# A change to a kernel

A Trainium2 kernel in raw Bass. Each change is traced through the code before it is run; then its result is given, and at the end why.

## The inputs

From the reference program:

~~~python
D_MODEL = 1024
BATCH = 1
SEQ = 1024
DEPTH = 2
N_HEADS_A = 8
HEAD_DIM_A = 64
ROT_DIM = HEAD_DIM_A // 4
ROPE_THETA = 500000.0
DILATED_BRANCHES = ((128, 1), (512, 4), (2048, 16))
N_HEADS_B = 4
DV_B = 128
DK_B = DV_B // 2
GATE_RANK = 16
GATE_TAU = 16.0
GLA_CHUNK = 64
D_SGU = D_MODEL
N_GROUPS_C = 8
GROUP_C = D_SGU // N_GROUPS_C
SGU_CHUNK = 128
D_FF = 2816
CONV_W = 3
A_WIDTH = N_HEADS_A * HEAD_DIM_A
B_QK = N_HEADS_B * DK_B
B_V = N_HEADS_B * DV_B
AB_SPLITS = (A_WIDTH, A_WIDTH, A_WIDTH, B_QK, B_QK, B_V, B_V, GATE_RANK)
W_IN_AB = 3 * A_WIDTH + 2 * B_QK + 2 * B_V + GATE_RANK
NEG = -1e30
EPS = 1e-6
kernel_name = 'hybrid_dilated_gla_sgu_convffn'
_drawn_inputs = setup_inputs
def setup_inputs(seed: int = 0) -> dict:
    key = jax.random.key(seed)
    ks = jax.random.split(key, 24)
    f32 = jnp.float32
    n_even = (DEPTH + 1) // 2
    n_odd = DEPTH // 2
    out_scale = (2 * DEPTH) ** -0.5
    def normal(k, shape, scale):
        return jax.random.normal(k, shape, f32) * scale
    def gain(k, shape):
        return 1.0 + 0.02 * jax.random.normal(k, shape, f32)
    x = normal(ks[0], (BATCH, SEQ, D_MODEL), 1.0)
    positions = (jnp.arange(SEQ, dtype=jnp.int32)[None, :]
                 + jax.random.randint(ks[1], (BATCH, 1), 0, 4096, dtype=jnp.int32))
    return {
        'x': x,
        'positions': positions,
        'norm_mix': gain(ks[2], (DEPTH, D_MODEL)),
        'norm_ffn': gain(ks[3], (DEPTH, D_MODEL)),
        'w_in_ab': normal(ks[4], (n_even, D_MODEL, W_IN_AB), D_MODEL ** -0.5),
        'w_gate_up': normal(ks[5], (n_even, GATE_RANK, B_QK), GATE_RANK ** -0.5),
        'b_gate_up': normal(ks[6], (n_even, B_QK), 0.1),
        'g_out_b': gain(ks[7], (n_even, DV_B)),
        'w_out_ab': normal(ks[8], (n_even, D_MODEL, D_MODEL), D_MODEL ** -0.5 * out_scale),
        'w_in_c': normal(ks[9], (n_odd, D_MODEL, 2 * D_SGU), D_MODEL ** -0.5),
        'g_sgu': gain(ks[10], (n_odd, D_SGU)),
        'w_spatial': normal(ks[11], (n_odd, N_GROUPS_C, SGU_CHUNK, SGU_CHUNK), SGU_CHUNK ** -0.5),
        'b_spatial': 1.0 + normal(ks[12], (n_odd, N_GROUPS_C, SGU_CHUNK), 0.05),
        'w_out_c': normal(ks[13], (n_odd, D_SGU, D_MODEL), D_SGU ** -0.5 * out_scale),
        'w_up': normal(ks[14], (DEPTH, D_MODEL, 2 * D_FF), D_MODEL ** -0.5),
        'conv_w': normal(ks[15], (DEPTH, CONV_W, 2 * D_FF), CONV_W ** -0.5),
        'conv_b': normal(ks[16], (DEPTH, 2 * D_FF), 0.01),
        'w_down': normal(ks[17], (DEPTH, D_FF, D_MODEL), D_FF ** -0.5 * out_scale),
        'norm_final': gain(ks[18], (D_MODEL,)),
    }
def setup_inputs(seed=0):
    import zlib
    import numpy as np
    out = dict(_drawn_inputs(seed))
    spreads = {}
    factors = {'norm_mix': 4.26,
     'norm_ffn': 5.096,
     'b_gate_up': 5.397,
     'g_out_b': 8.0,
     'g_sgu': 8.0,
     'b_spatial': 3.925,
     'conv_b': 8.0,
     'norm_final': 2.896}
    for name, (base, spread) in spreads.items():
        noise = np.random.default_rng([zlib.crc32(name.encode()), seed]).standard_normal(out[name].shape)
        drawn = base * np.exp(spread * noise) if base else spread * noise
        out[name] = jnp.asarray(drawn.astype(out[name].dtype))
    for name, factor in factors.items():
        out[name] = (out[name] * factor).astype(out[name].dtype)
    return out
~~~

## The kernel

This version passes the check below. Parts that the changes do not touch are left out, as marked.

~~~python
from collections import namedtuple
from contextlib import ExitStack
import numpy as np
import concourse.bass as bass
from concourse import mybir
F32 = mybir.dt.float32
F32R = mybir.dt.float32r
I32 = mybir.dt.int32
U32 = mybir.dt.uint32
ALU = mybir.AluOpType
ACT = mybir.ActivationFunctionType
P = 128
D = 1024
S = 1024
HALF = 512
# ... lines 16 to 63 left out
def build(nc, xT, pos, consts, logmul, gains, wgu, bgu, wgl, w_in, w_out, w_u, w_v, w_outc, wsT, bsp,
          w_up, w_dn, conv, outT):
    with ExitStack() as ctx:
        arena = -(-nc.sbuf_base // 64) * 64
        def sb(name, kb, shape, dt=F32):
            return nc.alloc_sbuf_tensor_at(name, shape, dt, offset=arena + int(kb * 1024))
        def sem(name):
            return ctx.enter_context(nc.semaphore(name))
        act_hi = sb("act_hi", 0, [P, KT, S], F32R)
        act_lo = sb("act_lo", 32, [P, KT, S], F32R)
        w_hi = sb("w_hi", 64, [P, 4, 1024], F32R)
        w_lo = sb("w_lo", 80, [P, 4, 1024], F32R)
        w_raw = sb("w_raw", 96, [P, 2, 1024])
        x = sb("x", 104, [P, KT, S])
        rstd = sb("rstd", 168, [P, S])
        sq = sb("sq", 172, [P, 2, S])
        acc = sb("acc", 180, [P, S])
        cst = sb("cst", 200, [P, C_N])
        gain = sb("gain", 202.25, [P, G_N])
        ones = sb("ones", 202.5, [P, P])
        cw = sb("cw", 203, [P, 2, 2 * FT, 4])
        tiny = sb("tiny", 204.5, [P, 64])
        carry = sb("carry", 204.75, [P, 4])
        t_hi = sb("t_hi", 136, [P, 4, 4, HALF], F32R)
        t12_lo = sb("t12_lo", 184, [P, 2, 4, HALF], F32R)
        t34_lo = sb("t34_lo", 104, [P, 4, 2, HALF], F32R)
        t12_raw = sb("t12_raw", 184, [P, 2, 4, HALF])
        t34_raw = [sb("t34_raw0", 72, [P, 2, HALF]), sb("t34_raw1", 88, [P, 2, HALF]), sb("t34_raw2", 76, [P, 2, HALF]),
                   sb("t34_raw3", 104, [P, 2, HALF])]
        xg_top = sb("xg_top", 92, [P, S])
        xg_low = [rstd, rstd, rstd, sb("xg_low3", 120, [P, S])]
        w_sum1 = sb("w_sum1", 128, [P, 4, HALF])
        w_sum = sb("w_sum", 2, [P, 4, 2 * S])[:, :, 0:HALF]
        snap = sb("snap", 34, [P, 3, 2 * S])[:, :, 0:HALF]
        fz = sb("fz", 172, [P, 2, S])
        fs = sb("fs", 180, [P, S])
        gst = sb("gst", 120, [P, 2, S])
        w_pair = [w_raw, sb("w_raw2", 128, [P, 2, S])]
        d_early = [sb(f"d_early{i}", 8 * i, [P, 2, HALF]) for i in range(4)]
        d_ring = [sb(f"d_ring{i}", kb, [P, 2, HALF]) for i, kb in enumerate((44, 48, 52, 56, 168, 172, 176, 180))]
        chain_a = sb("chain_a", 60, [P, NBLK, 2, HALF])
        chain_b = sb("chain_b", 0, [P, NBLK, 2, HALF])
        d_hi = sb("d_hi", 136, [P, 6, 2, HALF], F32R)
        d_lo = [sb(f"d_lo{i}", kb, [P, 2, HALF], F32R) for i, kb in enumerate((184, 188, 192, 196, 160, 164))]
        x_dram = [nc.dram_tensor(f"x_kept{i}", (KT, P, S), F32).ap() for i in range(2)]
        g_dram = [nc.dram_tensor(f"g_kept{i}", (FT, P, S), F32).ap() for i in range(2)]
        oT = sb("oT", 136, [P, KT, S])
        vs = sb("vs", 136, [P, KT, ST, P])
        cz = sb("cz", 184, [P, 2, S])
        bspb = sb("bspb", 192, [P, KT * P])
        wst = sb("wst", 196, [P, KT, P])
        ropeC = sb("ropeC", 184, [P, S])
        ropeS = sb("ropeS", 188, [P, S])
        lmul = sb("lmul", 192, [P, S])
        glT = sb("glT", 196, [P, S])
        scr = [104 + 4 * i for i in range(8)]
        b_k = [sb("b_k0", 88, [P, S]), sb("b_k1", scr[0], [P, S])]
        b_q = [sb("b_q0", 92, [P, S]), sb("b_q1", scr[1], [P, S])]
        b_cum, b_e = sb("b_cum", scr[2], [P, S]), sb("b_e", scr[3], [P, S])
        b_kd, b_qe = sb("b_kd", scr[4], [P, S]), sb("b_qe", scr[5], [P, S])
        b_vn = sb("b_vn", scr[6], [P, ST, 2 * P])
        b_la = sb("b_la", 72, [P, ST, P])
        b_kdn = sb("b_kdn", 76, [P, ST, P])
        b_vt = sb("b_vt", 136, [P, 2, S])
        b_st = sb("b_st", 144, [P, NCH, P])
        b_att = sb("b_att", 172, [P, S])
        b_v = sb("b_v", 180, [P, S])
# ... lines 131 to 144 stand in the diff
        pos_i = sb("pos_i", 164, [P, S], I32)
        r_a, r_n, r_r = sb("r_a", 176, [P, S]), sb("r_n", 160, [P, S]), sb("r_r", 164, [P, S])
        ident = cst[:, C_ID:C_ID + P]
        ps = ctx.enter_context(nc.psum_tensor("ps", [P, 8, HALF], F32))
        def slot2(r):
            b = 2 * (r % 4)
            return ps[:, b:b + 2, :].rearrange("p b n -> p (b n)")
        s_cst = sem("gains_loaded")
        s_tab = sem("tables_loaded")
        s_wglr = sem("w_gl_loaded")
        s_cmx = sem("mixer_c_constants_loaded")
        s_x = [sem(f"x_loaded{k}") for k in range(KT)]
        s_wdma = [sem("w_loaded0"), sem("w_loaded1")]
        s_wsplit = sem("w_split")
        s_whi = sem("w_hi_done")
        s_proj = sem("projected")
        s_out = sem("out_stored")
        s_setup = sem("setup_done")
        s_preload = sem("copy_function_loaded")
        Count = namedtuple("Count", "sem first")
        def past(count, n):
            return count.sem, count.first + n
        PER_NORM = {"sq": KT, "acc": KT - 1, "hi": KT, "lo": KT, "sum": 1, "var": 3, "ln": 1, "exp": 1, "rstd": 1}
        Norm = namedtuple("Norm", ("col", *PER_NORM))
        norm_sems = {name: sem("norm_" + name) for name in PER_NORM}
        BY_TILE = ("sq", "acc", "hi", "lo")
        norms = [Norm(col, *(Count(norm_sems[name], (n - (n > 2 and name in BY_TILE)) * per) for name, per in PER_NORM.items()))
                 for n, col in enumerate((G_MIX0, G_FFN0, G_MIX1, G_FFN1, G_FIN))]
        N_B = 0
        N_A = N_B + 6 * NBP
        N_WO = N_A + 3 * NHP
        N_F0 = N_WO + KT
        N_V = N_F0
        N_CU = N_V + 8
        N_WOC = N_CU + KT
        N_F1 = N_WOC + KT
        s_wgl = sem("w_gl_split")
        class Bsem:
            def __init__(self):
                self.ready = sem("b_result_ready")
                self.free = sem("b_result_taken")
                self.silu = sem("b_silu")
                self.gl = sem("b_gl_projected")
                self.glt = sem("b_gl_taken")
                self.min = sem("b_min")
                self.e = sem("b_exp_ln")
                self.la = sem("b_log_decay")
                self.dec = sem("b_decay_steps")
                self.state = sem("b_state")
                self.zero = sem("b_scores_zeroed")
                self.osq = [sem("b_out0_squared"), sem("b_out1_squared")]
                self.oe = [sem("b_out0_ln_exp"), sem("b_out1_ln_exp")]
                self.o = [sem("b_out0_steps"), sem("b_out1_steps")]
        B = Bsem()
        class Asem:
            def __init__(self):
                self.half = sem("a_first_half_projected")
                self.vt = sem("a_v_transposed")
                self.free = sem("a_proj_taken")
# ... lines 204 to 215 left out
        A = Asem()
# ... lines 217 to 310 left out
        class Csem:
            def __init__(self):
# ... lines 313 to 322 left out
                self.free = sem("c_result_taken")
# ... lines 324 to 358 left out
        def _(sp):
# ... lines 360 to 386 left out
            def ffn(F, layer, base, prev):
                def pair(p, s_free, count):
# ... lines 389 to 424 left out
                pair(0, s_wsplit, base)
                for m in range(KT):
                    sp.wait_ge(prev.added, m + 1)
                    sp.dma_start(x_dram[layer][m], x[:, m, :]).then_inc(s_x[m], 16)
                    if m == KT - 2:
                        pair(1, *past(F.wlo, 2))
                pair(2, *past(F.wlo, lows(1, GC)))
                for p in range(FT - 2):
                    if p + 3 < FT:
                        pair(p + 3, *past(F.wlo, lows(p + 1, GD)))
# ... lines 435 to 475 left out
        def _(pool):
            def split(parity, loaded, slot, done, *free):
                pool.wait_ge(s_wdma[parity], loaded)
                for s_free, count in free:
# ... lines 480 to 485 left out
            def plain(n, slot, *free):
                split(n % 2, 16 * (n // 2 + 1), slot, n + 2, *free)
            def looped(n0, i, per, slot, *free):
                split(n0 % 2, i * (8 * per) + 16 * (n0 // 2 + 1), slot, i * per + (n0 + 2), *free)
# ... lines 490 to 576 left out
        def b_out(kind, bp, a=0):
            slot = B_SEQ[b_index(kind, bp, a)][3]
            return ps[:, 2 * slot:2 * slot + 2, :].rearrange("p b n -> p (b n)")
# ... lines 580 to 583 left out
        def b_taken(n):
# ... lines 585 to 587 left out
            return B.free, sum(r[0] != "kv" for r in B_SEQ[:n + 1])
# ... lines 589 to 595 left out
        V0, V1, T0, T1, K0, Q0, K1, Q1 = range(8)
# ... lines 597 to 621 left out
        def _(pe):
# ... lines 623 to 665 left out
            def gate(bp):
# ... lines 667 to 669 left out
                for st in range(ST):
                    ins = pe.matmul(b_out("g", bp)[:, st * P:(st + 1) * P], glT[0:49, st * P:(st + 1) * P],
                                    wgu_sb[0:49, bp * P:(bp + 1) * P], start=True, stop=True)
                ins.then_inc(B.ready, 1)
            def cumulate(bp):
                slot_free("cum", bp)
                pe.wait_ge(B.la, bp + 1)
                for st in range(ST):
                    ins = pe.matmul(b_out("cum", bp)[:, st * P:(st + 1) * P], b_la[:, st, :], cst[:, C_U:C_U + P],
                                    start=True, stop=True)
                ins.then_inc(B.ready, 1)
            def kd_transposes(bp):
                slot_free("kd", bp)
                pe.wait_ge(B.dec, 6 * bp + 2)
                for st in range(ST):
                    ins = pe.transpose(b_out("kd", bp)[:, st * P:(st + 1) * P], b_kd[:, st * P:(st + 1) * P], ident)
                ins.then_inc(B.ready, 1)
            def bv_transposes(bp, h):
                slot_free("vt", bp, h)
                pe.wait_ge(*b_taken(b_index("v", bp, h)))
                for st in range(ST):
                    ins = pe.transpose(b_out("vt", bp, h)[:, st * P:(st + 1) * P], b_vt[:, h, st * P:(st + 1) * P], ident)
# ... lines 692 to 702 left out
            def chunk_scores(bp):
# ... lines 704 to 706 left out
                for st in range(ST):
                    cols = slice(st * P, (st + 1) * P)
                    for h in range(2):
# ... lines 710 to 712 left out
                        if st == ST - 1:
                            ins.then_inc(B.ready, 1)
            def chunk_out(bp):
# ... lines 716 to 719 left out
                for st in range(ST):
                    for h in range(2):
                        pe.matmul(b_out("o", bp, h)[:, st * P:(st + 1) * P], b_vn[:, st, h * P:(h + 1) * P],
                                  (b_att if h == 0 else b_cum)[:, st * P:(st + 1) * P],
                                  start=True, stop=True, skip_group_check=True)
                    for n in (2 * st, 2 * st + 1):
# ... lines 726 to 740 left out
            for k in range(KT + 1):
                if k < KT:
                    gl = ps[0:48, 2:4, :].rearrange("p b n -> p (b n)")
# ... lines 744 to 750 left out
                    if k < KT - 1:
                        with_high(False)
                    pe.wait_ge(*past(norms[0].lo, k + 1))
                    for h in range(2):
                        cols = slice(h * HALF, (h + 1) * HALF)
                        pe.matmul(gl[0:16, cols], wgl_both[:, k, 0:16], act_lo[:, k, cols], start=False, stop=False,
                                  skip_group_check=True)
                    if k == KT - 1:
                        ins = with_high(True)
                    if k == KT - 1:
                        ins.then_inc(B.gl, 1)
                if k == 1:
                    pe.wait_ge(s_wsplit, N_B + 1)
                if k >= 1:
                    wcols = slice((k - 1) * P, k * P)
                    ins = cross(b_out("k", 0), act_hi[:, k - 1, :], act_lo[:, k - 1, :], w_hi[:, 0, wcols],
                                w_lo[:, 0, wcols], k - 1, k == 1, k == KT)
            ins.then_inc(s_proj, 1)
            b_project("q", 0, 0, 5)
            pe.wait_ge(*past(norms[0].var, 1))
            b_project("v", 0, 0)
            gate(0)
            b_project("v", 0, 1)
            cumulate(0)
            b_project("r", 0, 0)
            kd_transposes(0)
            bv_transposes(0, 0)
            bv_transposes(0, 1)
            b_project("r", 0, 1)
            for g in range(3):
                chunk_kv(0, g)
            b_project("k", 1)
            chunk_kv(0, 3)
            chunk_scores(0)
            b_project("q", 1)
            chunk_out(0)
            b_project("v", 1, 0)
            gate(1)
            out_squares(0, 0)
            out_squares(0, 1)
            b_project("v", 1, 1)
            cumulate(1)
            b_project("r", 1, 0)
            kd_transposes(1)
            bv_transposes(1, 0)
            bv_transposes(1, 1)
            b_project("r", 1, 1)
            def half_tile(hp, t, h, bank, k):
                n = N_A + 3 * hp + t
                if k == 0:
                    pe.wait_ge(s_wsplit, n + 1)
                out, cols, wcols = ps[:, bank, :], slice(h * HALF, (h + 1) * HALF), slice(k * P, (k + 1) * P)
                pe.matmul(out, w_hi[:, n % 2, wcols], act_hi[:, k, cols], start=(k == 0), stop=False)
                pe.matmul(out, w_hi[:, n % 2, wcols], act_lo[:, k, cols], start=False, stop=False)
                ins = pe.matmul(out, w_lo[:, n % 2, wcols], act_hi[:, k, cols], start=False, stop=(k == KT - 1))
                if k == KT - 1:
                    ins.then_inc(A.half if h == 0 else s_proj, 1)
# ... lines 808 to 814 stand in the diff
                    part, k = j // 8, j % 8
                elif j < 18:
                    part, k = T0 + j - 16, 0
                else:
                    part, k = K0 + (j - 18) // 8, (j - 18) % 8
                if part == V0 or part == V1:
                    if k == 0 and hp:
                        pe.wait_ge(A.free, 6 * hp - 1 + part)
                    half_tile(hp, 0, part, part, k)
                elif part == T0 or part == T1:
                    v_transposes(hp, part - T0)
                elif part == K0 or part == Q0:
                    if k == 0:
                        pe.wait_ge(A.vn, 2 * hp + 1 + part - K0)
                    half_tile(hp, 1 + part - K0, 0, part - K0, k)
                else:
                    if k == 0:
                        pe.wait_ge(A.free, 6 * hp + 3 + part - K1)
                    half_tile(hp, 1 + part - K1, 1, part - K1, k)
            def wo_piece(m, j):
                kk, h = j // 2, j % 2
                k, n = WO_ORDER[kk], N_WO + m
                if j == 0:
                    pe.wait_ge(s_wsplit, n + 1)
                pe.wait_ge(WO.lo, kk + 1)
                out, cols, wcols = ps[:, 2 * m + h, :], slice(h * HALF, (h + 1) * HALF), slice(k * P, (k + 1) * P)
                pe.matmul(out, w_hi[:, n % 2, wcols], act_hi[:, k, cols], start=(kk == 0), stop=False)
                pe.matmul(out, w_hi[:, n % 2, wcols], act_lo[:, k, cols], start=False, stop=False)
                ins = pe.matmul(out, w_lo[:, n % 2, wcols], act_hi[:, k, cols], start=False, stop=(kk == KT - 1))
                if j == 2 * KT - 1:
                    ins.then_inc(s_proj, 1)
            def fill(U, part, parts):
                todo = pieces_of(U)
                for target, j in todo[len(todo) * part // parts:len(todo) * (part + 1) // parts]:
                    piece(target, j)
                mixed = wo_pieces_of(U)
                for j in mixed[len(mixed) * part // parts:len(mixed) * (part + 1) // parts]:
                    wo_piece(0, j)
            def scores(U):
                hp, qt, _ = unit(U)
                keys = (qt + 1) * P
                pe.wait_ge(A.rope, 20 * hp + (10 if qt < 4 else 20))
                if U >= 2:
                    pe.wait_ge(A.max, U)
                for c in range(0, keys, HALF):
                    n = min(HALF, keys - c)
                    for q, k in ((a_qh[hp % 2], a_kh[hp % 2]), (a_qh[hp % 2], a_kl[hp]), (a_ql[hp % 2], a_kh[hp % 2])):
                        for h in range(2):
                            rows = slice(64 * h, 64 * h + 64)
                            ins = pe.matmul(slot2(1 + h)[:, c:c + n], q[rows, qt * P:(qt + 1) * P], k[rows, c:c + n],
                                            start=(k is a_kh[hp % 2] and q is a_qh[hp % 2]), stop=(q is a_ql[hp % 2]))
                            if q is a_ql[hp % 2] and c + n == keys:
                                ins.then_inc(A.s, 1)
            def transposes(U, gi):
                qt = unit(U)[1]
                g = groups_before(U) + gi
                pe.wait_ge(A.e, U + 1)
                if g:
                    pe.wait_ge(A.ptf, g)
                for kt in range(4 * gi, min(4 * gi + 4, qt + 1)):
                    ins = pe.transpose(ps[:, 6, (kt % 4) * P:(kt % 4 + 1) * P], a_s[:, U % 3, kt * P:(kt + 1) * P], ident)
                ins.then_inc(A.pt, 1)
            def values(U):
# ... lines 878 to 883 left out
                for kt in range(qt + 1):
                    ins = pe.matmul(ps[:, 7, (U % 4) * 64:(U % 4 + 1) * 64], a_pt[:, U % 2, kt * P:(kt + 1) * P],
                                    a_vn[hp % 2][:, kt, 64 * h:64 * h + 64], start=(kt == 0), stop=(kt == qt))
                ins.then_inc(A.pv, 1)
            def out_transpose(n):
                pe.wait_ge(A.o, 2 * n + 2)
                pe.transpose(ps[:, 7, 256 + (n % 2) * P:256 + (n % 2 + 1) * P], a_o[:, n % 2, :], ident).then_inc(A.ot, 1)
# ... lines 891 to 937 left out
            def residual(O, base, first):
                for m in range(first, KT):
                    if m >= 4:
                        pe.wait_ge(O.added, m - 3)
                    elif O is WOC:
                        pe.wait_ge(C.free, 13 + m)
# ... lines 944 to 956 left out
            def ffn(F, norm, prev):
# ... lines 958 to 968 left out
                def product(p, i, bank, fresh):
                    slot, half, b = PRODUCTS[i - 1]
                    out = ps[:, bank, :]
# ... lines 972 to 981 left out
                def pair(p):
# ... lines 983 to 1003 left out
                def down(t, m):
# ... lines 1005 to 1008 left out
                    out = ps[:, 4 * (i % 2) + m, :]
# ... lines 1010 to 1018 left out
                for p in range(1, FT):
                    pair(p)
# ... lines 1021 to 1043 left out
            def last_sum(h):
                pe.wait_ge(*past(f1.hacc[h], KT - 1))
                pe.matmul(ps[:, 4 + h, :], ones[:], acc[:, LAST[h]], start=True, stop=True).then_inc(L[h].sum, 1)
            ffn(f0, norms[1], WO)
            def v_tile(half, st, ks=range(KT)):
                n = 8 * half + st
# ... lines 1050 to 1056 left out
                out = ps[:, bank, :]
                for k in ks:
                    i, kk = k // 2, k % 2
                    slot = SLOT[i]
                    if st == 0:
# ... lines 1062 to 1065 left out
                    pcols = slice(st * P, (st + 1) * P)
# ... lines 1067 to 1071 left out
                    elif st == ST - 1 and kk == 1:
                        ins.then_inc(C.slot, 1)
            for k in range(0, KT, 2):
                for st in range(3):
                    v_tile(0, st, (k, k + 1))
            for h in range(2):
                pe.wait_ge(*past(f0.hacc[h], KT - 1))
            for h in range(2):
                ins = pe.matmul(ps[:, 3 + 4 * h, :], ones[:], acc[:, LAST[h]], start=True, stop=True)
# ... lines 1081 to 1083 left out
            pe.wait_ge(*past(norms[2].rstd, 1))
            for st in range(ST):
                ins = pe.matmul(ps[:, 7, st:st + 1], rstd[0:1, st * P:(st + 1) * P], ones[0:1, 0:1], start=True, stop=True)
            ins.then_inc(C.rn, 1)
            for k in range(0, KT, 2):
                for st in range(5, ST):
                    v_tile(0, st, (k, k + 1))
            for k in range(0, KT, 2):
                for st in range(3):
                    v_tile(1, st, (k, k + 1))
            for st in range(3, ST):
                v_tile(1, st)
            def c_u(r, m):
                if r >= 4:
                    pe.wait_ge(C.free, r - 3)
# ... lines 1099 to 1105 left out
            for g in range(KT):
                r = 2 + g
                if r >= 4:
                    pe.wait_ge(C.free, r - 3)
# ... lines 1110 to 1117 left out
        def _(dve):
# ... lines 1119 to 1123 left out
            def norm_refine(norm):
                v, t = sq[:, 0, :], sq[:, 1, :]
                dve.wait_ge(*past(norm.exp, 1))
                dve.scalar_tensor_tensor(t, v, -0.5, rstd[:], ALU.mult, ALU.mult).then_inc(norm.var.sem, 1)
                dve.wait_ge(*past(norm.var, 2))
                dve.tensor_tensor(v, t, rstd[:], ALU.mult).then_inc(norm.var.sem, 1)
                dve.wait_ge(*past(norm.var, 3))
                dve.scalar_tensor_tensor(rstd[:], v, 1.5, rstd[:], ALU.add, ALU.mult).then_inc(norm.rstd.sem, 1)
# ... lines 1132 to 1152 left out
            dve.wait_ge(*past(norms[0].rstd, 1))
            dve.wait_ge(s_rope_v, 1)
            dve.tensor_tensor(glT[0:48, :], ps[0:48, 2:4, :].rearrange("p b n -> p (b n)"), rstd[0:48, :],
# ... lines 1156 to 1171 left out
            def rope_tables():
                dve.wait_ge(s_rope_a, 4)
                step(dve.tensor_tensor(ropeC[:], ropeC[:], rstd[:], ALU.mult))
                step(dve.scalar_tensor_tensor(ropeS[:], ropeS[:], cst[:, C_SGN:C_SGN + 1], rstd[:], ALU.mult, ALU.mult))
# ... lines 1176 to 1182 left out
            def take_kq(kind, bp):
                out = (b_k if kind == "k" else b_q)[bp]
                dve.tensor_tensor(out[:], ready(kind, bp), rstd[:], ALU.mult).then_inc(B.free, 1)
            def take_bv(bp, h):
                if bp:
                    dve.wait_ge(*b_count("vt", bp - 1, 1))
                dve.tensor_tensor(b_vt[:, h, :], ready("v", bp, h), rstd[:], ALU.mult).then_inc(B.free, 1)
            def log_sigmoid(bp):
# ... lines 1191 to 1193 left out
                dve.scalar_tensor_tensor(b_e[:], b_cum[:], 2.0, g, ALU.mult, ALU.subtract).then_inc(B.free, 1)
# ... lines 1195 to 1197 left out
            def decays(bp):
                dve.tensor_copy(b_cum[:], ready("cum", bp)).then_inc(B.free, 1)
# ... lines 1200 to 1206 left out
                if bp:
                    out_step(0, 0, 3)
# ... lines 1209 to 1212 left out
            def take_gate(bp, h):
                dve.tensor_tensor(oT[:, 4 + 2 * bp + h, :], ready("r", bp, h), rstd[:], ALU.mult).then_inc(B.free, 1)
            def take_by_position(bp):
                dve.tensor_copy(b_kdn[:].rearrange("p a b -> p (a b)"), ready("kd", bp)).then_inc(B.free, 1)
                for h in range(2):
                    dve.tensor_copy(b_vn[:, :, h * P:(h + 1) * P], ready("vt", bp, h).rearrange("p (a b) -> p a b", b=P)
                                    ).then_inc(B.free, 1)
# ... lines 1220 to 1236 left out
            def mask_scores(bp, h):
# ... lines 1238 to 1241 left out
                ins.then_inc(B.free, 1)
            def take_bo(bp, h):
                dve.tensor_copy((b_k if h == 0 else b_q)[bp][:], ready("o", bp, h)).then_inc(B.free, 1)
            def out_var(bp, h):
                v = out_variance(h)
                dve.tensor_scalar(v, ready("ss", bp, h), 1.0 / P, EPS, ALU.mult, ALU.add).then_inc(B.free, 1)
            def out_step(bp, h, step):
                v, y, o = out_variance(h), out_guess(bp, h), (b_k if h == 0 else b_q)[bp]
                c0 = 5 * bp
                if step == 0:
                    dve.wait_ge(B.oe[h], 2 * bp + 2)
                    dve.scalar_tensor_tensor(v, v, -0.5, y, ALU.mult, ALU.mult).then_inc(B.o[h], 1)
                    return
                dve.wait_ge(B.o[h], c0 + step)
                if step == 1:
                    dve.tensor_tensor(v, v, y, ALU.mult).then_inc(B.o[h], 1)
                elif step == 2:
                    dve.scalar_tensor_tensor(y, v, 1.5, y, ALU.add, ALU.mult).then_inc(B.o[h], 1)
                elif step == 3:
                    dve.wait_ge(B.osq[h], bp + 1)
                    dve.scalar_tensor_tensor(o[:], o[:], gain[:, G_OUT:G_OUT + 1], y, ALU.mult, ALU.mult).then_inc(B.o[h], 1)
                else:
                    dve.wait_ge(B.silu, 2 * bp + h + 1)
                    r = oT[:, 4 + 2 * bp + h, :]
                    dve.tensor_tensor(r, o[:], r, ALU.mult).then_inc(B.o[h], 1)
            take_kq("k", 0)
            take_kq("q", 0)
            take_bv(0, 0)
            log_sigmoid(0)
            log_decay(0)
            take_bv(0, 1)
            decays(0)
            take_by_position(0)
            take_gate(0, 1)
            for g in range(3):
                scan(0, g)
            take_kq("k", 1)
            scan(0, 3)
            zero_scores(0)
            mask_scores(0, 0)
            mask_scores(0, 1)
            angles()
            take_kq("q", 1)
            take_bo(0, 0)
            take_bo(0, 1)
            reduce_angles()
            take_bv(1, 0)
            log_sigmoid(1)
            out_var(0, 0)
            out_var(0, 1)
            log_decay(1)
            for step_n in range(3):
                out_step(0, 0, step_n)
            for step_n in range(3):
                out_step(0, 1, step_n)
            take_bv(1, 1)
            decays(1)
            take_by_position(1)
# ... lines 1300 to 1309 stand in the diff
                    dve.wait_ge(A.half, 3 * hp + 1)
                    if hp:
# ... lines 1312 to 1323 stand in the diff
                    else:
                        dve.wait_ge(s_proj, R_A + 3 * hp + 2 + is_q)
                    if n:
                        dve.wait_ge(A.rope, 5 * n)
                    dve.stream_shuffle(sh, psum, [(j + 8) % 16 if j < 16 else j for j in range(32)]).then_inc(A.rope, 1)
                    dve.tensor_tensor(out, psum, ropeC[:, cols], ALU.mult).then_inc(A.free, 1)
                    dve.wait_ge(A.rope, 5 * n + 1)
                    dve.tensor_tensor(sh, sh, ropeS[:, cols], ALU.mult).then_inc(A.rope, 1)
                    return
                dve.wait_ge(A.free, 6 * hp + 3 + 2 * h + is_q)
                dve.wait_ge(A.rope, 5 * n + 2)
                if stage == 1:
                    dve.tensor_tensor(out, out, sh, ALU.add).then_inc(A.rope, 1)
                    dve.wait_ge(A.rope, 5 * n + 3)
                    dve.tensor_copy(hi[:, cols], out).then_inc(A.rope, 1)
                    return
                dve.wait_ge(A.rope, 5 * n + 4)
                dve.tensor_tensor(lo[:, cols], out, hi[:, cols].bitcast(F32), ALU.subtract).then_inc(A.rope, 1)
            def top(U):
                keys = (unit(U)[1] + 1) * P
                dve.wait_ge(A.s, U + 1)
                if U >= 3:
                    dve.wait_ge(A.pt, groups_before(U - 2))
                if U >= 4:
                    dve.wait_ge(A.e, U - 3)
                dve.tensor_tensor_reduce(a_s[:, U % 3, 0:keys], slot2(1 + U % 2)[:, 0:keys], lmul[:, S - keys:S],
                                         -A_SCALE, 1e30, ALU.add, ALU.min, tiny[:, 8 + U % 4:9 + U % 4]).then_inc(A.max, 1)
            def take_out(U):
                n, h = U // 2, U % 2
                dve.wait_ge(A.e, U + 1)
                rl = tiny[:, 16 + U % 4:17 + U % 4]
                dve.reciprocal(rl, tiny[:, 12 + U % 4:13 + U % 4]).then_inc(A.rl, 1)
                dve.wait_ge(A.rl, U + 1)
                dve.wait_ge(A.pv, U + 1)
                if n >= 2:
                    dve.wait_ge(A.ot, n - 1)
                dve.tensor_scalar(a_o[:, n % 2, 64 * h:64 * h + 64], ps[:, 7, (U % 4) * 64:(U % 4 + 1) * 64], rl, None,
                                  ALU.mult).then_inc(A.o, 1)
            def take_transposed(n):
                dve.wait_ge(A.ot, n + 1)
                qt = n % ST
                dve.tensor_copy(oT[:, n // ST, qt * P:(qt + 1) * P], ps[:, 7, 256 + (n % 2) * P:256 + (n % 2 + 1) * P]
                                ).then_inc(A.of, 1)
            def take_part(hp, part, stages=(0, 1, 2)):
                if part < 2 and 0 in stages:
                    take_v(hp, part)
                for stage in stages:
                    if part >= K0:
                        rope(hp, (part - K0) % 2, (part - K0) // 2, stage)
            def split_low(O, j, k):
                dve.wait_ge(O.hi, j + 1)
# ... lines 1375 to 1387 stand in the diff
            out_var(1, 0)
            out_var(1, 1)
# ... lines 1390 to 1396 stand in the diff
                    take_transposed((U - 3) // 2)
                if U + 2 < UNITS:
                    top(U + 2)
                if U:
                    take_out(U - 1)
                if U > 1:
                    for target, part in parts_of(U - 2):
                        take_part(target, part, (2,))
                if U:
                    for target, part in parts_of(U - 1):
# ... lines 1407 to 1414 stand in the diff
                    split_low(WO, kk, WO_ORDER[kk])
            take_out(UNITS - 1)
            take_transposed(UNITS // 2 - 1)
            split_low(WO, KT - 1, NHP - 1)
            def residual(O, res, norm, F, layer):
                def combine(j):
                    dve.wait_ge(*past(F.xg, 2 * j + 2))
                    b11, b12 = xg_top[:, 0:HALF], xg_top[:, HALF:S]
                    b21, b22 = xg_low[j][:, 0:HALF], xg_low[j][:, HALF:S]
                    if j == 3:
                        dve.wait_ge(s_x[0], 48 + 32 * layer)
                    dve.tensor_tensor(t12_raw[:, 0, j, :], b12, b11, ALU.subtract).then_inc(F.tadd.sem, 1)
                    dve.tensor_tensor(t34_raw[j][:, 0, :], b22, b12, ALU.subtract).then_inc(F.tadd.sem, 1)
                    dve.wait_ge(*past(F.tadd, 4 * j + 1))
                    dve.tensor_tensor(t12_raw[:, 1, j, :], b22, t12_raw[:, 0, j, :], ALU.subtract).then_inc(F.tadd.sem, 1)
                    dve.wait_ge(*past(F.tadd, 4 * j + 3))
                    dve.tensor_tensor(t34_raw[j][:, 1, :], b21, t12_raw[:, 1, j, :], ALU.subtract).then_inc(F.tadd.sem, 1)
                    dve.wait_ge(*past(F.tadd, 4 * j + 4))
                    dve.wait_ge(*past(F.thi, 2 * j + 1))
                    dve.tensor_tensor(t12_lo[:, :, j, :], t12_raw[:, :, j, :], t_hi[:, 0:2, j, :].bitcast(F32), ALU.subtract
                                      ).then_inc(F.tlo.sem, 1)
                def low34(j):
                    if j < 3:
                        dve.wait_ge(s_x[j + 1], 48 + 32 * layer)
                    dve.wait_ge(*past(F.thi, 2 * j + 2))
                    dve.tensor_tensor(t34_lo[:, (j + 1) % 4, :, :], t34_raw[j][:], t_hi[:, 2:4, j, :].bitcast(F32),
                                      ALU.subtract).then_inc(F.tlo.sem, 1)
                for m in range(KT):
                    if O is WO:
                        dve.wait_ge(s_x[m], 32)
                    dve.wait_ge(s_proj, res + m + 1)
                    dve.tensor_tensor(x[:, m, :], x[:, m, :], slot2(m), ALU.add).then_inc(O.added, 1)
                    if 1 <= m < KT - 1:
                        accumulate(norm, m - 1)
                    if 3 <= m < KT - 2:
                        combine(m - 3)
                    if m == KT - 2:
                        for k in range(KT - 1):
                            act_low(norm, k)
                act_low(norm, KT - 1)
                accumulate(norm, KT - 2)
                accumulate(norm, KT - 1)
                combine(3)
                norm_var(norm, slot2(0))
                for j in range(4):
                    low34(j)
                norm_refine(norm)
            residual(WO, R_WO, norms[1], f0, 0)
            def ffn(F, layer, norm, nxt, last):
                def first(t):
                    dve.wait_ge(*past(F.prod, t + 1))
                    dve.tensor_tensor(fz[:, t, :], slot2(2 + t), rstd[:], ALU.mult).then_inc(F.ev.sem, 1)
                def taps(p, t):
                    tile = 2 * p + t
                    fc = slot2(2 + t)
                    dve.wait_ge(*past(F.cid, tile + 1))
                    dve.scalar_tensor_tensor(fc[:, 1:S], fz[:, t, 0:S - 1], cw[:, layer, tile, 1:2], fc[:, 1:S],
                                             ALU.mult, ALU.add).then_inc(F.tap.sem, 1)
# ... lines 1473 to 1487 left out
                def finish(p):
                    dve.wait_ge(*past(F.prod, products(p, P4)))
                    dve.tensor_tensor(fz[:, 1, 0:HALF], ps[:, p % 2, :], rstd[:, 0:HALF], ALU.mult).then_inc(F.ev.sem, 1)
# ... lines 1491 to 1494 left out
                def first_pair():
# ... lines 1496 to 1499 left out
                    dve.tensor_tensor(fz[:, 0, 0:HALF], ps[:, 3, :], snap[:, 0, :], ALU.add).then_inc(F.ev.sem, 1)
# ... lines 1501 to 1503 left out
                    dve.tensor_tensor(fz[:, 1, HALF:S], snap[:, 2, :], rstd[:, HALF:S], ALU.mult).then_inc(F.ev.sem, 1)
                    dve.wait_ge(*past(F.prod, products(1, P3)))
                    dve.tensor_tensor(fz[:, 0, HALF:S], ps[:, 2, :], snap[:, 1, :], ALU.add).then_inc(F.ev.sem, 1)
                    dve.wait_ge(*past(F.ev, taken(1, C12)))
                    dve.tensor_tensor(fz[:, 0, :], fz[:, 0, :], rstd[:], ALU.mult).then_inc(F.ev.sem, 1)
                    gate(0)
                def pair(p):
                    dve.wait_ge(*past(F.prod, products(p, P2)))
                    dve.wait_ge(*past(F.snap, 3 * p - 2))
                    dve.tensor_tensor(fz[:, 0, 0:HALF], ps[:, 3, :], snap[:, 0, :], ALU.add).then_inc(F.ev.sem, 1)
# ... lines 1514 to 1518 left out
                    dve.tensor_tensor(fz[:, 1, HALF:S], ps[:, p % 2, :], snap[:, 2, :], ALU.add).then_inc(F.ev.sem, 1)
                    dve.wait_ge(*past(F.ev, taken(p, C22)))
                    dve.tensor_tensor(fz[:, 1, HALF:S], fz[:, 1, HALF:S], rstd[:, HALF:S], ALU.mult).then_inc(F.ev.sem, 1)
# ... lines 1522 to 1524 left out
                    dve.tensor_tensor(fz[:, 0, HALF:S], ps[:, 2, :], snap[:, 1, :], ALU.add).then_inc(F.ev.sem, 1)
                    dve.wait_ge(*past(F.ev, taken(p, C12)))
                    dve.tensor_tensor(fz[:, 0, :], fz[:, 0, :], rstd[:], ALU.mult).then_inc(F.ev.sem, 1)
# ... lines 1528 to 1560 left out
                def add(n):
# ... lines 1562 to 1569 left out
                    dve.tensor_tensor(x[:, m:m + 2, LAST[h]], x[:, m:m + 2, LAST[h]], ps[:, bank:bank + 2, :], op
# ... lines 1571 to 1580 left out
                dve.wait_ge(*past(norm.rstd, 1))
# ... lines 1582 to 1585 left out
                dve.tensor_tensor(snap[:, 2, :], ps[:, 1, :], snap[:, 2, :], ALU.add).then_inc(F.ev.sem, 1)
                first_pair()
                finish(1)
                for p in range(2, FT):
                    pair(p)
# ... lines 1591 to 1623 left out
            dve.tensor_scalar(sq[:, 0, :].rearrange("p (b n) -> p b n", b=2), ps[:, 3:8:4, :], 1.0 / D, EPS, ALU.mult, ALU.add
# ... lines 1625 to 1627 left out
            dve.tensor_copy(tiny[:, 20:28], ps[:, 7, 0:8]).then_inc(C.rnf, 1)
# ... lines 1629 to 1643 left out
            for st in range(ST):
                dve.tensor_scalar(vs[:, :, st, :], vs[:, :, st, :], y8[:, st:st + 1], None, ALU.mult).then_inc(C.vn, 1)
            def c_scale(r, m):
# ... lines 1647 to 1649 left out
                dve.tensor_tensor(cz[:, m % 2, :], slot2(r), rstd[:], ALU.mult).then_inc(C.free, 1)
# ... lines 1651 to 1656 left out
            for g in range(KT):
                r = 2 + g
                dve.wait_ge(C.ready, g + 1)
                dve.scalar_tensor_tensor(vs[:, g, :, :], slot2(r).rearrange("p (a b) -> p a b", b=P),
                                         gain[:, G_SGU + g:G_SGU + g + 1],
                                         bspb[:, None, g * P:(g + 1) * P].to_broadcast([P, ST, P]),
                                         ALU.mult, ALU.add).then_inc(C.free, 1)
            dve.wait_ge(C.free, 10)
# ... lines 1665 to 1676 left out
            def last_add(m):
                dve.wait_ge(*past(f1.dres, m + 1))
                dve.wait_ge(*past(f1.xadd, 9 + m // 2))
                dve.tensor_tensor(x[:, m, LAST[1]], x[:, m, LAST[1]], ps[:, m, :], ALU.add).then_inc(L[1].added, 1)
            def last_var(h):
                dve.wait_ge(L[h].sum, 1)
                dve.tensor_scalar(sq[:, 0, LAST[h]], ps[:, 4 + h, :], 1.0 / D, EPS, ALU.mult, ALU.add).then_inc(L[h].step, 1)
            def last_refine(h):
                v, t, y = sq[:, 0, LAST[h]], sq[:, 1, LAST[h]], rstd[:, LAST[h]]
# ... lines 1686 to 1692 left out
            def last_scale(h, items):
                cols = LAST[h]
                for i in items:
                    k = HALF_TILES[h][i]
                    dve.wait_ge(L[h].gained, i + 1)
                    dve.tensor_tensor(x[:, k, cols], x[:, k, cols], rstd[:, cols], ALU.mult).then_inc(L[h].out, 1)
# ... lines 1699 to 1717 left out
        def _(act):
            def guess(norm):
                act.wait_ge(*past(norm.var, 1))
                act.activation(rstd[:], sq[:, 0, :], ACT.Ln).then_inc(norm.ln.sem, 1)
                act.wait_ge(*past(norm.ln, 1))
                act.activation(rstd[:], rstd[:], ACT.Exp, scale=-0.5).then_inc(norm.exp.sem, 1)
# ... lines 1724 to 1788 left out
            def take_vn(hp, h):
# ... lines 1790 to 1792 left out
                act.activation(a_vn[hp % 2][:, 4 * h:4 * h + 4, :].rearrange("p a b -> p (a b)"), ps[:, h, :], ACT.Copy
# ... lines 1794 to 1802 left out
            def take(U, gi):
# ... lines 1804 to 1807 left out
                act.activation(a_pt[:, U % 2, 4 * gi * P:(4 * gi + n) * P], ps[:, 6, 0:n * P], ACT.Copy).then_inc(A.ptf, 1)
# ... lines 1809 to 1883 left out
            def ffn(F, layer, norm, nxt, last):
# ... lines 1885 to 1896 left out
                def snap_of(p, i, bank, after):
# ... lines 1898 to 1900 left out
                    act.activation(snap[:, i, :], ps[:, bank, :], ACT.Copy).then_inc(F.snap.sem, 1)
# ... lines 1902 to 2011 left out
            for n in range(16):
                half, st = n // 8, n % 8
                act.wait_ge(s_proj, R_V + n + 1)
                vv = vs[:, 4 * half:4 * half + 4, st, :]
                act.activation(vv, ps[:, V_BANKS[n % 6], :].rearrange("p (a b) -> p a b", b=P), ACT.Gelu_apprx_tanh,
                               scale=tiny[:, 20 + st:21 + st]).then_inc(C.vf, 1)
# ... lines 2018 to 2024 left out
            for m in range(KT - 1):
                act.wait_ge(C.free, m + 1 if m < 2 else 8 + m + 1)
# ... lines 2027 to 2031 left out
            act.wait_ge(C.free, 8 + KT)
# ... lines 2033 to 2038 left out
            def last_guess(h):
                y = rstd[:, LAST[h]]
# ... lines 2041 to 2100 left out
~~~

## The check

Each version is built for the chip and then run in the instruction-level simulator with its race detector on. The run must end, and the outputs must be finite and agree with the reference within bounds. A version can fail by a data race, a semaphore race, a deadlock, NaN or inf, wrong values, a read of memory that it has not written, or a refusal by the build. The simulator fills memory that was never written with NaN and refuses most reads of bytes that still belong to an earlier tile. The race detector takes semaphore waits and drains, with what follows from them, as order. Queue order serves between TensorE's matmuls and transposes, except in the row-tile case below; on another engine it does not order a compute instruction's write after an earlier compute instruction's read, whatever the distance. It also counts as data races, when nothing orders them, two engines on one PSUM bank and 32-partition quadrant, reads included; two matmuls from different row tiles of one tiling mode into one bank and quadrant; and two Pool instructions in which different Q7 cores both read or both write the same 16 partitions, the cores being counted from each operand's start partition. A wait on an engine's compute instruction covers its earlier compute instructions. Most reads of SBUF or PSUM bytes last written under another tensor's name are refused, padding included.

## Change 1, to the kernel above

~~~diff
--- before.py
+++ after.py
@@ -131,14 +131,14 @@
         wgu_sb = sb("wgu_sb", 205, [P, 256])
         wgl_raw = sb("wgl_raw", 188, [P, KT, 16])
         wgl_both = sb("wgl_both", 206, [P, KT, 48], F32R)
-        a_vt = sb("a_vt", 92, [P, S])
+        a_vt = [sb("a_vt0", 136, [P, S]), sb("a_vt1", 92, [P, S])]
         a_vn = [sb("a_vn0", 88, [P, ST, P]), sb("a_vn1", scr[1], [P, ST, P])]
         a_kh = [sb("a_kh0", 72, [P, S], F32R), sb("a_kh1", scr[2], [P, S], F32R)]
         a_qh = [sb("a_qh0", 76, [P, S], F32R), sb("a_qh1", scr[3], [P, S], F32R)]
         a_kl1 = sb("a_kl1", scr[0], [P, S], F32R)
         a_kl = [sb("a_kl0", 140, [P, S], F32R), a_kl1, sb("a_kl2", 196, [P, S], F32R), a_kl1]
         a_ql = [sb("a_ql0", 148, [P, S], F32R), sb("a_ql1", 180, [P, S], F32R)]
-        a_sh = [sb("a_sh0", 176, [P, S]), sb("a_sh1", scr[4], [P, S])]
+        a_sh = [sb("a_sh0", 176, [P, S]), sb("a_sh1", scr[4], [P, S]), sb("a_sh2", 136, [P, S])]
         a_s = sb("a_s", scr[5], [P, 3, S])
         a_pt = sb("a_pt", 172, [P, 2, S])
         a_o = sb("a_o", 205, [P, 2, P])
@@ -808,7 +808,7 @@
             def v_transposes(hp, h):
                 pe.wait_ge(A.free, 6 * hp + 1 + h)
                 for st in range(4 * h, 4 * h + 4):
-                    ins = pe.transpose(ps[:, h, (st % 4) * P:(st % 4 + 1) * P], a_vt[:, st * P:(st + 1) * P], ident)
+                    ins = pe.transpose(ps[:, h, (st % 4) * P:(st % 4 + 1) * P], a_vt[hp > 0][:, st * P:(st + 1) * P], ident)
                 ins.then_inc(A.vt, 1)
             def piece(hp, j):
                 if j < 16:
@@ -1300,10 +1300,6 @@
             take_gate(1, 1)
             scan(1, 0)
             scan(1, 1)
-            rope_tables()
-            out_step(0, 0, 4)
-            out_step(0, 1, 3)
-            out_step(0, 1, 4)
             def take_v(hp, h):
                 cols = slice(h * HALF, (h + 1) * HALF)
                 if h == 0:
@@ -1312,12 +1308,13 @@
                         dve.wait_ge(A.vn, 2 * hp)
                 else:
                     dve.wait_ge(s_proj, R_A + 3 * hp + 1)
-                dve.tensor_tensor(a_vt[:, cols], ps[:, h, :], rstd[:, cols], ALU.mult).then_inc(A.free, 1)
+                dve.tensor_tensor(a_vt[hp > 0][:, cols], ps[:, h, :], rstd[:, cols], ALU.mult).then_inc(A.free, 1)
             def rope(hp, is_q, h, stage):
                 cols, n = slice(h * HALF, (h + 1) * HALF), 4 * hp + 2 * h + is_q
                 psum = ps[:, is_q, :]
                 hi, lo = ((a_qh[hp % 2], a_ql[hp % 2]) if is_q else (a_kh[hp % 2], a_kl[hp]))
-                sh, out = a_sh[hp > 0][:, 0:HALF], a_sh[hp > 0][:, HALF:S]
+                pair = a_sh[2 if n == 3 else hp > 0]
+                sh, out = pair[:, 0:HALF], pair[:, HALF:S]
                 if stage == 0:
                     if h == 0:
                         dve.wait_ge(A.half, 3 * hp + 2 + is_q)
@@ -1375,13 +1372,17 @@
                 t = oT[:, k, :] if O is WO else vs[:, k, :, :].rearrange("p a b -> p (a b)")
                 dve.tensor_tensor(act_lo[:, k, :], t, act_hi[:, k, :].bitcast(F32), ALU.subtract).then_inc(O.lo, 1)
             scan(1, 2)
+            out_step(0, 0, 4)
             take_part(0, V0)
             scan(1, 3)
             zero_scores(1)
             take_part(0, V1)
             mask_scores(1, 0)
             mask_scores(1, 1)
+            rope_tables()
             take_part(0, K0)
+            out_step(0, 1, 3)
+            out_step(0, 1, 4)
             take_bo(1, 0)
             take_bo(1, 1)
             take_part(0, Q0)
@@ -1390,7 +1391,7 @@
             take_part(0, K1)
             top(0)
             top(1)
-            take_part(0, Q1)
+            take_part(0, Q1, (0,))
             for U in range(UNITS):
                 hp, u = U // 16, U % 16
                 if U % 2 and U >= 3:
@@ -1407,8 +1408,10 @@
                         take_part(target, part, (1,))
                 for target, part in parts_of(U):
                     take_part(target, part, (0,))
-                if U < 5:
-                    for n in (2 * U, 2 * U + 1):
+                if U < 2:
+                    take_part(0, Q1, (1 + U,))
+                if U < 6:
+                    for n in range(max(2 * U - 1, 0), min(2 * U + 1, 10)):
                         out_step(1, 1 - n // 5, n % 5)
                 kk = U - 16 * (NHP - 1) - WO_START + 1
                 if 0 <= kk < KT - 1:
~~~

### Trace

1. The hunks in order.
   - `a_vt` becomes two buffers: `a_vt0` at 136 KiB for hp 0 and `a_vt1` at 92. `a_sh` gains `a_sh2` at 136.
   - `v_transposes` (PE) reads `a_vt[hp > 0]`.
   - `rope_tables()` and `out_step(0,0,4)`, `(0,1,3)`, `(0,1,4)` leave the point after `scan(1, 1)`.
   - `take_v` writes the new buffer.
   - `rope` uses `a_sh2` when n == 3.
   - `out_step(0,0,4)` now precedes V0, `rope_tables` precedes K0, and the other two steps follow K0.
   - Only stage 0 of Q1 remains before the unit loop.
   - Stages 1 and 2 of Q1 move to U = 0 and U = 1, and the ten `out_step(1,...)` calls spread over U = 0..5.

2. Does `a_vt0` (136..140) destroy live bytes? `b_vt` is [P,2,S] at 136..144, so `a_vt0` covers b_vt head 0. PE reads it in `bv_transposes(1, 0)`. DVE takes that result in `take_by_position(1)` through `ready("vt", 1, h)`, which precedes `take_v(0, 0)`. PE is therefore past those reads. `oT[:, 0, :]` has the same bytes, and its first printed write is `take_transposed(0)` at U = 3.

3. Who writes `a_vt0` before PE reads it? `take_v(0, h)` writes columns h*512..h*512+511 under that name and raises A.free to 1, then 2. `v_transposes(0, h)` waits `A.free, 1 + h`. For hp >= 1 both sides select `a_vt1`, so the names agree. These are fp32 SBUF operands, as before.

4. Can `a_sh2` overwrite `a_vt0` while PE transposes it? n = 4*hp + 2*h + is_q = 3 only for hp 0, h 1, is_q 1, which is Q1. Its stage 0 waits `s_proj, R_A + 0 + 2 + 1`. PE raises that at the last Q1 piece, and pieces run V0, V1, T0, T1, K0, Q0, K1, Q1. The transposes are earlier PE work and are covered by that wait.

5. The Q1 chain with its numbers.
   - Stage 0 waits A.rope 15; K1 (n = 2) ends at 15. The shuffle gives 16, the wait for 16 is met, and the multiply gives 17.
   - Stage 1 at U = 0 waits A.free 6 and A.rope 17, adds (18), waits 18, copies (19).
   - Stage 2 at U = 1 waits 19 and gives 20.
   - K0, Q0, K1 and Q1 raise A.free to 3, 4, 5, 6, so the wait for 6 holds.

6. Could PE need rope 20 too early? `scores(U)` waits 10 for qt < 4 and 20 for qt >= 4. `take_out` and `take_transposed` use n = U // 2 and qt = n % ST, so qt 4 starts at U = 8. Its `top(8)` is issued in loop trip 6, after stage 2 in trip 1. PE before that needs only 10, reached by Q0. The late writes go to columns 512..1023 of `a_qh0` and `a_ql0`, while units of qt < 4 read query columns below 512. Hp 1's first rope (n = 4) waits 20. `parts_of` is left out, but its piece order places both V parts and both transposes ahead of K0.

7. Does `oT[:, 0, :]` overwrite live `a_sh2`? `take_transposed(0)` at U = 3 writes 136..136.5, inside `sh`. The last reader of `sh` is the stage 1 add, and DVE waited for its increment (18) before the copy. `out` is 138..140, covered by oT columns 512 up, first written by `take_transposed(4)`. That needs A.ot 5, hence unit 8, whose scores waited for rope 20. The write after the read is ordered by waits, not by the DVE queue.

8. Why is a separate pair used? `a_sh0` is 176..180 and `a_pt` is 172..180. ACT fills a_pt slot 1 at U = 1, and Q1 no longer uses those bytes. K1's reads precede `top(1)`, whose A.max leads through the exponentials to the a_pt writes.

9. Moved `out_step(0,0,4)`: it reads `b_k[0]` at 88, which `a_vn0` later covers. ACT writes a_vn0 after the V transposes, which wait on A.free from `take_v(0, 0)`. That instruction follows this step on DVE, and a wait on an engine's compute instruction covers its earlier compute instructions. Its own wait for B.o[0] 4 comes from step 3 in `decays(1)`.

10. Moved `out_step(0,1,3)` and `(0,1,4)`: they use `b_q[0]` at 92. The old single `a_vt` sat there, so the move needed `a_vt0`. The next writer at 92 is `a_vt1` for hp 1, later and after many DVE waits. K0 writes 176, 72 and 140, not 92. `take_bo(1, h)` writes `b_k1` and `b_q1`, still after these steps. Does the guess y of (0,1) survive `scan(1,2)`, `scan(1,3)` and `zero_scores(1)`? The body of `out_guess` is left out, so its bytes cannot be placed; this remains the open risk.

11. `rope_tables` next to K0: the multiply `psum * ropeC` has no table wait in `rope`. Formerly `out_step(0,1,4)` waited for step (0,1,3), issued after the tables, and so covered them. The Trainium skill's Vector page warns that the DRAIN does not make a same-engine read after write safe. Now the order depends on `step(...)`. Its argument is an instruction already issued, so a wait inside `step` comes after that instruction. The body is left out; the printed lines show no missing wait with certainty. `s_rope_a` 4 comes from ACT work after `reduce_angles`, and nothing printed ties it to the V parts.

12. The spread of `out_step(1,...)`: U = 0 gives n 0; U = 1 gives 1, 2; U = 2 gives 3, 4; U = 3 gives 5, 6; U = 4 gives 7, 8; U = 5 gives 9. All ten run once and in order. Head 1 still finishes at U = 2, and head 0 ends one unit later, reading `b_k1` at 104. `a_kl1` at 104 is written by stage 2 of hp 1's K parts, behind V0, V1 and the transposes. B.o waits keep the same counts. The guess bytes of head 1 until U = 2 against `a_sh2` are again in left-out lines.

13. Weighing: no printed line gives a certain fault. The riskiest printed access is `a_sh2` over `a_vt0` and `oT[:, 0, :]`, closed by the s_proj wait and by the A.rope waits 18 and 20. The residual doubts are the places of `out_guess` and the wait within `step`. The forecast is that the version passes.

Verdict before the run: it passes the check (chance of passing: 70 in 100).

### Result

The version passed the check. It also gave the right result on a Trainium2 chip.

## Why change 1 passed

A near version read memory that it had not written, or went out of bounds:

~~~text
RuntimeError: Attempt to read data for sbuf tensor b_q1_114 (id: 71) accessed memory that's potentially conflicting with
  - a_vn1_132 (line 69, 
~~~

From that version to this one:

~~~diff
--- before.py
+++ after.py
@@ -1411,6 +1411,7 @@
                 if U < 2:
                     take_part(0, Q1, (1 + U,))
-                if 2 <= U < 12:
-                    out_step(1, 1 - (U - 2) // 5, (U - 2) % 5)
+                if U < 6:
+                    for n in range(max(2 * U - 1, 0), min(2 * U + 1, 10)):
+                        out_step(1, 1 - n // 5, n % 5)
                 kk = U - 16 * (NHP - 1) - WO_START + 1
                 if 0 <= kk < KT - 1:
~~~

The tight place is `b_q[1]`. `b_q1` and `a_vn1` both start at `scr[1]`, 108 KiB, so head 1's output from `take_bo(1, 1)` must be used up before ACT's `take_vn` for hp 1 writes `a_vn1`.

The line that keeps this is `for n in range(max(2 * U - 1, 0), min(2 * U + 1, 10))` with `out_step(1, 1 - n // 5, n % 5)`. Head 1 gets n = 0 at U = 0, n = 1 and 2 at U = 1, n = 3 and 4 at U = 2. Steps 3 and 4, which read `b_q1`, are issued in trip 2; in the old pacing step 3 was in trip 1 and step 4 in trip 2. Head 0 ends at U = 5 and reads `b_k1`, at 104 KiB.

The near version used `if 2 <= U < 12` with one step per unit. Its head 1 ran step 3 at U = 5 and step 4 at U = 6. The message names a read of `b_q1` against `a_vn1`. The reader is likely step 3 at U = 5, the first of head 1's steps whose printed operands name `b_q1`; the message does not name the instruction. The deciding rule is the check's: most reads of bytes last written under another tensor's name are refused. The addresses come from the code.

The trace in hindsight. The forecast was right, but the reasons leave out the deciding pair. Step 12 recounts the pacing correctly ("Head 1 still finishes at U = 2") and tests only `b_k1` against `a_kl1`; it never sets `b_q1` against `a_vn1`, both at 108 KiB. Step 13 ranks `a_sh2` as the riskiest printed access, while the near run failed on that other pair. 

Steps 6, 10, 11 and 12 rest partly on left-out lines: the body of `out_guess`, the body of `step`, and the order from `parts_of`. The pass settles, for the simulator, the doubts about the guess bytes and about the table reads after `rope_tables()`. The chip run gave the right result but does not by itself prove those orders.

To carry over. When steps are spread over more loop trips, recount the trip of each buffer's last read and compare it with the first write of every tensor that shares its address, for each head's buffer separately.
